# A change to a kernel

A Trainium2 kernel in raw Bass. Each change is traced through the code before it is run; then its result is given, and at the end why.

## The inputs

From the reference program:

~~~python
D_MODEL = 1024
BATCH = 1
SEQ = 512
DEPTH = 2
N_MIXERS = 2
N_NSA_LAYERS = (DEPTH + 1) // 2
N_RG_LAYERS = DEPTH // 2
EPS = 1e-6
NSA_HEADS = 16
NSA_GROUPS = 4
NSA_HPG = NSA_HEADS // NSA_GROUPS
HEAD_DIM = 64
CMP_STRIDE = 16
CMP_BLOCK = 2 * CMP_STRIDE
CMP_HIDDEN = 256
SEL_BLOCK = 64
SEL_TOP_N = 8
WINDOW = 512
Q_BLOCK = 128
N_BRANCH = 3
Q_DIM = NSA_HEADS * HEAD_DIM
KV_DIM = NSA_GROUPS * HEAD_DIM
NSA_IN = Q_DIM + 6 * KV_DIM + N_BRANCH * NSA_HEADS
RNN_WIDTH = 1408
RNN_BLOCKS = 16
RNN_BLOCK_W = RNN_WIDTH // RNN_BLOCKS
CONV_WIDTH = 4
RG_C = 8.0
FFN_HIDDEN = ((8 * D_MODEL // 3 + 255) // 256) * 256
N_ATTN_LAYERS = (DEPTH + 1) // 2
N_RWKV_LAYERS = DEPTH // 2
DA_HEADS = 8
DA_HEAD_DIM = D_MODEL // (2 * DA_HEADS)
DA_QBLOCK = 128
RMS_EPS = 1e-5
RW_HEAD = 64
RW_HEADS = D_MODEL // RW_HEAD
RW_DECAY_LORA = max(32, int(round(1.8 * D_MODEL ** 0.5 / 32)) * 32)
RW_AAA_LORA = max(32, int(round(1.8 * D_MODEL ** 0.5 / 32)) * 32)
RW_GN_EPS = 64e-5
def setup_inputs(seed=0):
    out = dict(first_inputs(seed))
    for name, value in second_inputs(seed + 1).items():
        if name != "x":
            out[name + "_2"] = value
    return out
def setup_inputs(seed=0):
    import zlib
    import numpy as np
    out = dict(_drawn_inputs(seed))
    spreads = {}
    factors = {'nsa_cmp_pos': 3.14,
     'nsa_q_gain': 5.862,
     'nsa_k_gain': 5.378,
     'rg_b_a': 8.0,
     'rg_b_x': 8.0,
     'attn_subln_g_2': 6.655,
     'rw_w1_2': 8.0,
     'rw_w2_2': 8.0,
     'rw_a0_2': 5.053,
     'rw_k_k_2': 7.627,
     'rw_k_a_2': 5.778,
     'rw_lnx_g_2': 21.73,
     'rw_lnx_b_2': 25.229,
     'moe_rg_b_2': 4.776,
     'moe_re_b_2': 6.945}
    for name, (base, spread) in spreads.items():
        noise = np.random.default_rng([zlib.crc32(name.encode()), seed]).standard_normal(out[name].shape)
        drawn = base * np.exp(spread * noise) if base else spread * noise
        out[name] = __import__('jax').numpy.asarray(drawn.astype(out[name].dtype))
    for name, factor in factors.items():
        out[name] = (out[name] * factor).astype(out[name].dtype)
    return out
~~~

## The kernel

This version passes the check below. Parts that the changes do not touch are left out, as marked.

~~~python
import math
from contextlib import ExitStack
import concourse.bass as bass
from concourse import mybir
F32 = mybir.dt.float32
F32R = mybir.dt.float32r
BF16 = mybir.dt.bfloat16
I32 = mybir.dt.int32
U32 = mybir.dt.uint32
P = 128
SEQ = 512
D = 1024
KD = D // P
# ... lines 14 to 28 left out
        self.eng, self.sem, self.n, self.base = eng, sem, 0, None
# ... lines 30 to 62 left out
class EarlyWeights:
    def __init__(self, B, name, st, kt, cols, loads, tile=None, head=0, second=False, side="left"):
        self.B, self.head = B, head
        self.w = st.enter_context(B.nc.sbuf_tensor(name + "_w0", [P, kt, cols], F32, side=side)) if tile is None else tile
        self.loaded = B.sem(name + "_w0_loaded")
        self.loads = loads(self.w, 0)
        self.second = None
        if second:
            self.second = st.enter_context(B.nc.sbuf_tensor(name + "_w1", [P, kt, cols], F32))
            self.second_loaded = B.sem(name + "_w1_loaded")
            self.second_loads = loads(self.second, 1)
        if head:
            self.hi = st.enter_context(B.nc.sbuf_tensor(name + "_h0", [P, head, cols], F32R, side=side))
            self.lo = st.enter_context(B.nc.sbuf_tensor(name + "_l0", [P, head, cols], F32R, side=side))
            self.head_hi, self.head_lo = B.sem(name + "_head_hi"), B.sem(name + "_head_lo")
    def take_high(self, act):
        act.wait_ge(self.loaded, 16 * len(self.loads))
        self.B.nc.scalar.activation(self.hi[:], self.w[:, 0:self.head], self.B.ACT.Copy).then_inc(self.head_hi, 1)
    def take_low(self, dve):
        dve.wait_ge(self.head_hi, 1)
        self.B.nc.vector.tensor_tensor(self.lo[:], self.w[:, 0:self.head], self.hi[:].bitcast(F32), self.B.ALU.subtract).then_inc(self.head_lo, 1)
    def load(self, sp):
        for dst, src in self.loads:
            sp.dma_start(dst, src).then_inc(self.loaded, 16)
        if self.second is not None:
            for dst, src in self.second_loads:
                sp.dma_start(dst, src).then_inc(self.second_loaded, 16)
def dense(B, name, n, tiles, kt, kp, width, loads, x, act_body=None, dve_body=None, unrolled=False, xhi=None, xlo=None, is_split=False, pool_body=None, dve_head=None, norm=None, early=None, sp_tail=None, slots=None, coming=None):
    nc, ACT, ALU = B.nc, B.ACT, B.ALU
    with ExitStack() as st:
        if slots is None:
            w2 = st.enter_context(nc.sbuf_tensor(name + "_w", [kp, 2, kt, tiles * width], F32))
            slots = (w2[:, 0], w2[:, 1])
        whi = st.enter_context(nc.sbuf_tensor(name + "_whi", [kp, 2, kt, tiles * width], F32R))
        wlo = st.enter_context(nc.sbuf_tensor(name + "_wlo", [kp, 2, kt, tiles * width], F32R))
        if xhi is None:
            xhi = st.enter_context(nc.sbuf_tensor(name + "_xhi", [kp, kt, SEQ], F32R))
        if xlo is None:
            xlo = st.enter_context(nc.sbuf_tensor(name + "_xlo", [kp, kt, SEQ], F32R))
# ... lines 102 to 107 left out
        head = early.head if early else 0
# ... lines 109 to 112 left out
        ahead = early is not None and early.second is not None
# ... lines 114 to 165 left out
        def _(act):
# ... lines 167 to 195 left out
            elif not is_split:
                for k in range(kt):
                    if between and k == head:
                        rest_high()
                    nc.scalar.activation(xhi[:, k], x[:, k], ACT.Copy).then_inc(x_hi_done, 1)
            def shifted():
                if norm:
                    for k in range(kt):
                        norm.shift(act, k, xhi[:, k]).then_inc(x_hi_done, 1)
# ... lines 205 to 210 left out
        def _(dve):
# ... lines 212 to 217 left out
            def body(i, slot, r):
# ... lines 219 to 227 left out
                else:
                    dve.wait_ge(hi_done, i + 1)
                    nc.vector.tensor_tensor(wlo[:, slot], slots[slot], whi[:, slot].bitcast(F32), ALU.subtract).then_inc(lo_done, 1)
# ... lines 231 to 240 left out
            elif not is_split:
                for k in range(kt):
# ... lines 243 to 245 left out
                    nc.vector.tensor_tensor(xlo[:, k], x[:, k], xhi[:, k].bitcast(F32), ALU.subtract).then_inc(x_split, 1)
            def split():
                if norm:
                    norm.ready_to_scale(dve)
                    for k in range(kt + 1):
                        if k < kt:
                            norm.scale(dve, k)
                        if k:
                            dve.wait_ge(x_hi_done, k)
                            norm.remainder(k - 1, xlo[:, k - 1], xhi[:, k - 1]).then_inc(x_split, 1)
# ... lines 256 to 262 left out
        last = B.nc.tensor.matmul(out[c * 32:(c + 1) * 32, 0:P], B.ones_d[:, 0:32], src[:, c * P:(c + 1) * P], start=(k == 0), stop=(k == KD - 1))
# ... lines 264 to 266 left out
        last = B.nc.tensor.matmul(out[:, c * P:(c + 1) * P], B.ident[:, 32 * c:32 * c + 1].broadcast_to([P, P]), rows, start=True, stop=True)
    return last
class RmsModulate:
    def __init__(self, B, name, st, gain, layer, part, scaled, rstd, summed_early=False):
        nc = B.nc
        self.summed_early = summed_early
        self.B, self.gain, self.layer, self.part, self.t, self.rstd = B, gain, layer, part, scaled, rstd
# ... lines 274 to 281 left out
        B = self.B
# ... lines 283 to 285 left out
        B = self.B
# ... lines 287 to 289 left out
        B = self.B
# ... lines 291 to 301 left out
        B = self.B
# ... lines 303 to 305 left out
        B = self.B
# ... lines 307 to 309 left out
        B, ALU = self.B, self.B.ALU
        B.nc.vector.scalar_tensor_tensor(out=self.coef[:], in0=B.modT[:, self.layer, self.part + 1], scalar=1.0,
                                         in1=B.cols(self.gain, self.layer * KD, KD), op0=ALU.add, op1=ALU.mult).then_inc(self.coef_ready, 1)
# ... lines 313 to 319 left out
        B, ALU = self.B, self.B.ALU
        B.nc.vector.scalar_tensor_tensor(out=self.t[:, k], in0=B.xT[:, k], scalar=self.coef[:, k:k + 1], in1=self.ps[:],
                                         op0=ALU.mult, op1=ALU.mult).then_inc(self.scaled, 1)
    def remainder(self, k, xlo, xhi):
        B, ALU = self.B, self.B.ALU
        return B.nc.vector.scalar_tensor_tensor(out=xlo, in0=self.t[:, k], scalar=B.modT[:, self.layer, self.part, k:k + 1],
                                                in1=xhi.bitcast(F32), op0=ALU.add, op1=ALU.subtract)
def constants(B, norm, early):
    nc, A = B.nc, B.A
    ACT, ALU = B.ACT, B.ALU
    with ExitStack() as st:
        ps = st.enter_context(nc.psum_tensor("c_ps", [P, 7, 512], F32))
        xrow = st.enter_context(nc.sbuf_tensor("c_xrow", [P, TC, D], F32))
        vrow = st.enter_context(nc.sbuf_tensor("c_vrow", [P, NV, P], F32))
        modw = st.enter_context(nc.sbuf_tensor("c_modw", [P, KD, 2 * D], F32))
        modrow = st.enter_context(nc.sbuf_tensor("c_modrow", [P, 512], F32))
        m_loaded = [B.sem(f"c_m_loaded{k}") for k in range(KD)]
        cond_ready, m_summed, m_rowed, m_turned, vec_ready = (B.sem("c_" + s) for s in ("cond_ready", "m_summed", "m_rowed", "m_turned", "vec_ready"))
        ones_ready = B.sem("c_ones_ready")
        psM, psR = ps[:, 6], ps[:, 0]
# ... lines 340 to 345 stand in the diff
        B.vec = {}
        dmas = []
        for tile, rows in enumerate(B.vector_rows):
            at = 0
            for name, ap, n, width in rows:
                dmas.append((vrow[at:at + n, tile, 0:width], ap))
                if name in B.upper_copies:
                    dmas.append((vrow[at:at + n, tile, width:2 * width], ap))
# ... lines 354 to 367 left out
        def _(dve):
            nc.vector.memset(vrow[:], 0.0).then_inc(masks_zero, 1)
            nc.vector.memset(B.ones_d[:], 1.0 / D).then_inc(ones_ready, 1)
# ... lines 371 to 393 left out
        def _(act):
            act.dma_start(xrow[:], A["x"].rearrange("b (c p) d -> p (b c) d", p=P)).then_inc(x_loaded, 16)
            w = A["ada_w"][0].rearrange("(k p) n -> p k n", p=P)
            for k in range(KD):
                act.dma_start(modw[:, k], w[:, k, 0:2 * D]).then_inc(m_loaded[k], 16)
# ... lines 399 to 468 left out
def add_mixed(B, layer, part, tiles=2):
# ... lines 470 to 476 left out
def ffn(B, layer, next_weights=None):
    nc, A, ACT, ALU = B.nc, B.A, B.ACT, B.ALU
    w_in = A["ffn_w_in"][layer].rearrange("(k p) n -> p k n", p=P)
    w_out = A["ffn_w_out"][layer].rearrange("(k p) n -> p k n", p=P)
    KF = FFN // P
    with ExitStack() as st:
        with ExitStack() as s2:
            normed = s2.enter_context(nc.sbuf_tensor(f"ffn{layer}_normed", [P, KD, SEQ], F32))
            rstd = s2.enter_context(nc.sbuf_tensor(f"ffn{layer}_rstd", [P, SEQ], F32))
        hhi = st.enter_context(nc.sbuf_tensor(f"ffn{layer}_hhi", [P, KF, SEQ], F32R))
        hlo = st.enter_context(nc.sbuf_tensor(f"ffn{layer}_hlo", [P, KF, SEQ], F32R))
        came = st.enter_context(nc.sbuf_tensor(f"ffn{layer}_came", [P, 2 * KD * 2 * P], F32))
        in_slots = tuple(came[:, q * KD * 2 * P:(q + 1) * KD * 2 * P].rearrange("p (k n) -> p k n", k=KD) for q in range(2))
        out_first = came[:, 0:KF * P].rearrange("p (k n) -> p k n", k=KF)
        out_loads = lambda w, i: [(w[:, :, :], w_out[:, :, bass.ds(i * P, P)])]
        early = EarlyWeights(B, f"ffn{layer}_out", st, KF, P, out_loads, out_first, head=KD)
        with ExitStack() as s2:
            xhi = s2.enter_context(nc.sbuf_tensor(f"ffn{layer}_xhi", [P, KD, SEQ], F32R))
            xlo = s2.enter_context(nc.sbuf_tensor(f"ffn{layer}_xlo", [P, KD, SEQ], F32R))
            norm = RmsModulate(B, f"n2_{layer}", s2, "norm2_g", layer, 3, normed, rstd[:])
            gated = s2.enter_context(nc.sbuf_tensor(f"ffn{layer}_silu", [P, 2, SEQ], F32))
            h = gated
            h_chain = B.sem(f"ffn{layer}_h_chain")
            def loads(w, i):
                return [(w[:, :, 0:P], w_in[:, :, bass.ds(i * P, P)]),
                        (w[:, :, P:2 * P], w_in[:, :, bass.ds(i * P + FFN, P)])]
            def product(dve, i, slot, ps):
                nc.vector.tensor_tensor(h[:, slot], gated[:, slot], ps[:, 1], ALU.mult).then_inc(h_chain, 1)
                dve.wait_ge(h_chain, i * 2 + 1)
                row = lambda T: T[:, bass.ds(i, 1)].rearrange("p o t -> p (o t)")
                nc.vector.tensor_copy(row(hhi), h[:, slot]).then_inc(h_chain, 1)
                dve.wait_ge(h_chain, i * 2 + 2)
                nc.vector.tensor_tensor(row(hlo), h[:, slot], row(hhi).bitcast(F32), ALU.subtract)
            dense(B, f"ffn{layer}_in", KF, 2, KD, P, P, loads, None,
                  act_body=lambda i, slot, ps: nc.scalar.activation(gated[:, slot], ps[:, 0], ACT.Silu),
                  dve_body=product, xhi=xhi, xlo=xlo, norm=norm, sp_tail=early.load, slots=in_slots, coming=early)
        out_second = st.enter_context(nc.sbuf_tensor(f"ffn{layer}_out_w1", [P, KF, P], F32))
        coming = next_weights() if next_weights else None
        dense(B, f"ffn{layer}_out", KD, 1, KF, P, P,
              out_loads, None, dve_body=add_mixed(B, layer, 5, tiles=1), xhi=hhi, xlo=hlo, is_split=True, early=early, slots=(out_first, out_second[:]),
              sp_tail=coming.load if coming else None, coming=coming)
def nsa(B):
    nc, A, ACT, ALU = B.nc, B.A, B.ACT, B.ALU
# ... lines 520 to 530 left out
    with ExitStack() as st:
# ... lines 532 to 539 left out
        early = EarlyWeights(B, "nsa_in", x_scope, KD, 2 * P, loads, head=7)
        constants(B, norm, early)
        xhi = x_scope.enter_context(nc.sbuf_tensor("nsa_xhi", [P, KD, SEQ], F32R))
        xlo = x_scope.enter_context(nc.sbuf_tensor("nsa_xlo", [P, KD, SEQ], F32R))
        wg = x_scope.enter_context(nc.sbuf_tensor("nsa_wg", [P, KD, 48], F32))
        w2 = x_scope.enter_context(nc.sbuf_tensor("cp_w2", [P, 2, 2, HD], F32))
# ... lines 546 to 560 left out
        with ExitStack() as s2:
# ... lines 562 to 576 left out
            def rows(v, s):
# ... lines 578 to 772 left out
        ohi = st.enter_context(nc.sbuf_tensor("nsa_ohi", [P, KD, SEQ], F32R))
        olo = st.enter_context(nc.sbuf_tensor("nsa_olo", [P, KD, SEQ], F32R))
        w_out = A["nsa_w_out"][0]
        wo = w_out.rearrange("(a h n d) m -> h d a n m", a=2, h=2, n=4)
        def out_loads(w, i):
            return [(w[h * HD:(h + 1) * HD, 4 * a:4 * a + 4], wo[h, :, a, :, bass.ds(i * 256, 256)]) for h in range(2) for a in range(2)]
        out_first = st.enter_context(nc.sbuf_tensor("nsa_out_w2", [P, KD, 256], F32))
        early = EarlyWeights(B, "nsa_out", st, KD, 256, out_loads, head=KD // 2, second=True)
        nsa_attention(B, projT, kz, kcz, vnat, vcz, gates, ohi, olo, early)
        dense(B, "nsa_out", 4, 2, KD, P, P, out_loads, None, dve_body=add_mixed(B, 0, 2), xhi=ohi, xlo=olo, is_split=True, early=early, slots=(out_first[:], early.second[:]))
def nsa_attention(B, projT, kz, kcz, vnat, vcz, gates, ohi, olo, early):
    nc, A, ACT, ALU = B.nc, B.A, B.ACT, B.ALU
    X = mybir.AxisListType.X
    UNITS = [(it, i, b) for it in range(8) for i in range(TC) for b in range(2)]
    U = len(UNITS)
    PARTS = [(0, p) for p in range(2, 6)] + [(1, p) for p in range(2)]
# ... lines 789 to 791 left out
        sb = lambda name, shape, dt=F32: st.enter_context(nc.sbuf_tensor("na_" + name, shape, dt))
# ... lines 793 to 1023 left out
def rg_lru(B):
    nc, A, ACT, ALU = B.nc, B.A, B.ACT, B.ALU
# ... lines 1026 to 1029 left out
    with ExitStack() as st:
        yhi = st.enter_context(nc.sbuf_tensor("rg_yhi", [P, KR, SEQ], F32R))
        ylo = st.enter_context(nc.sbuf_tensor("rg_ylo", [P, KR, SEQ], F32R))
        came = st.enter_context(nc.sbuf_tensor("rg_came", [P, KD * 2 * P], F32))
        out_loads = lambda w, i: [(w[:, :, :], w_out[:, :, bass.ds(i * P, P)])]
        early = EarlyWeights(B, "rg_out", st, KR, P, out_loads, came[:, 0:KR * P].rearrange("p (k n) -> p k n", k=KR))
# ... lines 1036 to 1040 left out
        xhi = yhi[:, 0:KD]
        xlo = ylo[:, 0:KD]
# ... lines 1043 to 1104 left out
        with ExitStack() as s2:
# ... lines 1106 to 1126 left out
            def _(sp):
                early.load(sp)
                for m in range(2 * KD):
                    if m >= 2:
                        sp.wait_ge(m_summed, m - 1)
                    sp.dma_start(modw[:, m % 2], ada_w[:, m // 2, (1 + m % 2) * 2 * D:(2 + m % 2) * 2 * D]).then_inc(m_loaded[m % 2], 16)
# ... lines 1133 to 1255 left out
        scope.close()
        dense(B, "rg_out", KD, 1, KR, P, P,
              out_loads, None, dve_body=add_mixed(B, 1, 2, tiles=1), xhi=yhi, xlo=ylo, is_split=True, early=early)
ALPHA = (2 * 2) ** 0.25
def add_deepnorm(B):
    nc, ALU = B.nc, B.ALU
    def body(dve, i, slot, ps):
        x = B.xT[:, bass.ds(i * 2, 2)]
        return nc.vector.scalar_tensor_tensor(out=x, in0=x, scalar=ALPHA, in1=ps, op0=ALU.mult, op1=ALU.add)
    return body
def qkv_loads(B):
# ... lines 1267 to 1279 stand in the diff
    LAMBDA_INIT = 0.8 - 0.6 * math.exp(0.0)
    SC = HD ** -0.5
    N = KD * TC
    LAST = TC - 1
    with ExitStack() as st:
        ohi = st.enter_context(nc.sbuf_tensor("da_ohi", [P, KD, SEQ], F32R))
        olo = st.enter_context(nc.sbuf_tensor("da_olo", [P, KD, SEQ], F32R))
        out_loads = lambda w, i: [(w[:, :, :], w_o[:, :, bass.ds(i * 256, 256)])]
        early = EarlyWeights(B, "da_out", st, KD, 256, out_loads, head=KD // 2)
        with ExitStack() as s2:
# ... lines 1290 to 1316 left out
            def _(sp):
# ... lines 1318 to 1320 left out
                sp.dma_start(spare, zero[:].unsqueeze(1).broadcast_to([P, (ROOM - EXPERTS) * BLK // P, D])).then_inc(cleared, 16)
# ... lines 1322 to 1389 left out
            def _(act):
# ... lines 1391 to 1411 left out
                def take_out(n):
                    act.wait_ge(o_turned, n + 1)
                    nc.scalar.activation(ohi[:, n], psV[:].rearrange("p i q -> p (i q)"), ACT.Copy, scale=gain).then_inc(hi_taken, 1)
# ... lines 1415 to 1440 left out
            def _(dve):
# ... lines 1442 to 1505 left out
                variances(1)
                factors(1)
                for n in range(4, KD):
                    scale(n)
# ... lines 1510 to 1525 stand in the diff
    X = mybir.AxisListType.X
    y_dram = B.y_dram
    KH = HID // P
    with ExitStack() as st:
        sb = lambda s, name, shape, dt=F32: s.enter_context(nc.sbuf_tensor(N + name, shape, dt))
# ... lines 1531 to 1540 stand in the diff
            ids = sb(s2, "ids", [P, TC], I32)
            idsf = sb(s2, "idsf", [P, TC])
            before = sb(s2, "before", [P, P])
            g4 = sb(s2, "g4", [P, 3, TC, GROUPS])
            g1 = sb(s2, "g1", [P, 10, TC])
            sel = sb(s2, "sel", [P, TC, GROUPS, EPG])
            e8 = sb(s2, "e8", [P, 5, TC, EPG])
            pick = sb(s2, "pick", [P, 3, TC, GROUPS, EPG])
            e32 = sb(s2, "e32", [P, 4, EXPERTS])
            blocks = sb(s2, "blocks", [P, EXPERTS], I32)
            ahead = sb(s2, "ahead", [P, TC, EXPERTS])
# ... lines 1552 to 1557 left out
            hT = scratch[:, KD * BLK:KD * BLK + P]
# ... lines 1559 to 1562 left out
            sq = (room[:, 0, 0:SEQ], room[:, 1, 0:SEQ])
            mean, rstd = room[:, 2, 0:P], room[:, 2, P:2 * P]
            ps = s2.enter_context(nc.psum_tensor(N + "ps", [P, 8, 512], F32))
            psM, psV, psX = ps[:, 0], ps[:, 1], ps[:, 6, 0:D // 4]
            psLT = [ps[q * HD:q * HD + GROUPS + EXPERTS, 2, 0:SEQ // 2] for q in range(2)]
            psL = [ps[:, bank, 0:2 * HD].rearrange("p (c n) -> p c n", c=2) for bank in (3, 0)]
            psR, psC = (ps[:, b, 0:TC * EXPERTS].rearrange("p (c e) -> p c e", c=TC) for b in (0, 1))
            psG, psU, psGU, psY = ps[:, 3, 0:P], ps[:, 3, P:2 * P], ps[:, 3, 0:2 * P], ps[:, 5, 0:D // 4]
            summed, mean_taken, averaged, centred, squared, varied, rooted, inverted, spreaded = (B.sem(N + s) for s in (
                "summed", "mean_taken", "averaged", "centred", "squared", "varied", "rooted", "inverted", "spreaded"))
            scaled, normed, logits_summed, logits_taken = (B.sem(N + s) for s in ("scaled", "normed", "logits_summed", "logits_taken"))
# ... lines 1574 to 1580 stand in the diff
            gu_done = B.sem(N + "gu_done")
            all_stored = B.sem(N + "all_stored")
            x_ready, silu_done, h_made, h_ready, down_done, y_taken = (B.sem(N + s) for s in (
                "x_ready", "silu_done", "h_made", "h_ready", "down_done", "y_taken"))
            block = s2.enter_context(nc.Block())
            key, higher, keyT, blocksT = (sel[:].rearrange("p c g e -> p (c g e)")[:, 32 * i:32 * i + 32] for i in range(4))
            turn, turnT, later, over = (L[:].rearrange("p c n -> p (c n)")[:, 32 * i:32 * i + 32] for i in range(4))
            psRank, psBegin, psPlan = ps[:, 3, 128:160], ps[:, 3, 160:192], ps[0:1, 3, 192:256]
            FIXED = UNITS // PARTS + 1
            def end_of(eng, q, top=MAXB):
# ... lines 1591 to 1603 left out
                return pairs
            @block.sync
            def _(sp):
                w_gu, w_down = A["moe_w_gu_2"], A["moe_w_down_2"]
# ... lines 1608 to 1620 stand in the diff
                sp.wait_ge(plan_ready, 1)
                for u in range(UNITS, PARTS * EXPERTS):
                    q, part = (u - UNITS) // PARTS, (u - UNITS) % PARTS
                    if u % PARTS == 0:
                        e = expert_at(sp, u // PARTS)
# ... lines 1626 to 1628 left out
                    load(u, e if u // PARTS >= FIXED else u // PARTS)
# ... lines 1630 to 1638 left out
            def _(pe):
# ... lines 1640 to 1667 left out
                for c in range(TC):
                    rows = slice(HD * (c // 2), HD * (c // 2) + GROUPS + EXPERTS)
# ... lines 1670 to 1679 left out
                nc.tensor.matmul(psRank, B.ones[0:EXPERTS], higher[0:EXPERTS], start=True, stop=True).then_inc(rank_summed, 1)
                pe.wait_ge(placed, 1)
                nc.tensor.matmul(psBegin, blocksT[0:EXPERTS, 0:1].broadcast_to([EXPERTS, P]), later[0:EXPERTS], start=True, stop=True).then_inc(begin_summed, 1)
                pe.wait_ge(order_ready, 1)
                nc.tensor.matmul(psPlan[:, 0:EXPERTS], over[0:EXPERTS, 0:1], higher[0:EXPERTS], start=True, stop=True)
                nc.tensor.matmul(psPlan[:, EXPERTS:], idsf[0:EXPERTS, 0:1], higher[0:EXPERTS], start=True, stop=True).then_inc(plan_summed, 1)
                def gather(n):
                    for c in range(TC):
                        for j in range(4):
                            last = nc.tensor.matmul(psX[j * BLK:(j + 1) * BLK].rearrange("p (q n) -> p q n", q=2), hot[:, c],
                                                    rows_of(c)[:, j::4], start=(c == 0), stop=(c == TC - 1))
                    last.then_inc(x_gathered, 1)
# ... lines 1692 to 1704 stand in the diff
                    last.then_inc(gu_done, 1)
                    pe.wait_ge(hot_ready, b + 2)
                    gather(b + 1)
                    pe.wait_ge(y_taken, b + 1)
                    unit_here(2)
# ... lines 1710 to 1716 stand in the diff
                pe.wait_ge(hot_ready, 1)
                gather(0)
                pe.wait_ge(plan_ready, 1)
                for e in range(EXPERTS):
# ... lines 1721 to 1724 left out
                pe.wait_ge(down_done, end_of(pe, EXPERTS - 1))
# ... lines 1726 to 1729 left out
            def _(act):
# ... lines 1731 to 1744 left out
                for q in range(2):
                    nc.scalar.activation(LT[q * HD:q * HD + GROUPS + EXPERTS], psLT[q], ACT.Copy).then_inc(logits_taken, 1)
                for u in range(2 * TC):
                    c, q = u // 2, u % 2
                    act.wait_ge(x_turned, u + 1)
                    nc.scalar.activation(rows_of(c)[:, 4 * q:4 * q + 4].rearrange("p g (k i) -> p g k i", k=KH),
                                         ps[:, 4 + u % 4].rearrange("p (g i k) -> p g k i", g=4, k=KH), ACT.Copy).then_inc(x_taken, 1)
# ... lines 1752 to 1755 left out
                def gate_and_store(b, s, j):
# ... lines 1757 to 1761 left out
                    nc.scalar.activation(y[:, s], psY, ACT.Copy).then_inc(y_taken, 1)
                    act.wait_ge(y_taken, b + 2)
                    for q in range(4):
                        rows = y_dram[:, q * 256:(q + 1) * 256].rearrange("(b t) n -> t b n", t=BLK)[:, bass.ds(b, 1)].rearrange("t o n -> t (o n)")
                        act.dma_start(rows, y[q * BLK:(q + 1) * BLK, s]).then_inc(y_stored[s], 16)
# ... lines 1767 to 1772 left out
            def _(dve):
# ... lines 1774 to 1783 left out
                V.tensor_copy(cur[:], iota[:, 0:BLK]).then_inc(cur_ready, 1)
# ... lines 1785 to 1805 left out
                V.tensor_tensor(g4[:, 0], lg, wide(g1[:, 0], GROUPS), ALU.subtract).then_inc(g_shifted, 1)
# ... lines 1807 to 1824 left out
                head, some = slice(0, EXPERTS), slice(FIXED, EXPERTS)
# ... lines 1826 to 1829 left out
                V.tensor_tensor(higher[head], keyT[head], key[head], ALU.is_gt).then_inc(keyed, 1)
# ... lines 1831 to 1840 left out
                V.tensor_tensor(later[head], turn[head], turnT[head], ALU.is_gt).then_inc(placed, 1)
# ... lines 1842 to 1853 left out
                def make_hot(n):
                    dve.wait_ge(cur_ready, n + 1)
                    V.tensor_tensor(hot2[:], cur[:].unsqueeze(1).unsqueeze(1).broadcast_to([P, 2, TC, BLK]),
                                    destf[:].rearrange("p (k c) -> p k c", k=2).unsqueeze(3).broadcast_to([P, 2, TC, BLK]), ALU.is_equal).then_inc(hot_compared, 1)
                    dve.wait_ge(hot_compared, n + 1)
                    V.tensor_tensor(hot[:], hot2[:, 0], hot2[:, 1], ALU.add).then_inc(hot_ready, 1)
                    V.tensor_scalar(cur[:], cur[:], float(BLK), None, ALU.add).then_inc(cur_ready, 1)
                make_hot(0)
                V.transpose(over[head], e32[head, 3])
                V.scalar_tensor_tensor(out=higher[head], in0=turnT[head], scalar=float(FIXED), in1=iof[head, head], op0=ALU.add, op1=ALU.is_equal).then_inc(order_ready, 1)
                dve.wait_ge(plan_summed, 1)
                V.tensor_copy(plan[:], psPlan).then_inc(plan_ready, 1)
                def turn_x(n):
                    dve.wait_ge(x_gathered, n + 1)
                    V.transpose(scratch[:, 0:KD * BLK], psX).then_inc(x_ready, 1)
# ... lines 1869 to 1878 left out
                link(V.tensor_tensor(gate[:, 1], gate[:, 0], g1[:, 6], ALU.mult))
                def gate_and_turn(b, s, j):
# ... lines 1881 to 1884 left out
                    V.transpose(hT, h).then_inc(h_ready, 1)
                    turn_x(b + 1)
                    make_hot(b + 2)
                each_pair(dve, gate_and_turn)
# ... lines 1889 to 1894 stand in the diff
    nc, ACT, ALU = B.nc, B.ACT, B.ALU
    with ExitStack() as st:
        sb = lambda name, shape: st.enter_context(nc.sbuf_tensor(N + "e_" + name, shape, F32))
        yg, sq, done = sb("yg", [P, 2, TC, D]), sb("sq", [P, D]), sb("done", [P, TC, D])
        gain, bias = sb("gain", [P, D]), sb("bias", [P, D])
        scaled_ident, gate_diag = sb("scaled_ident", [P, P]), sb("gate_diag", [P, TC, P])
        total, less, spare, root, rstd = (sb(x, [P, TC]) for x in ("total", "less", "spare", "root", "rstd"))
        ps = st.enter_context(nc.psum_tensor(N + "e_ps", [P, TC, D], F32))
        got = [[B.sem(f"{N}e_got{k}{c}") for c in range(TC)] for k in range(2)]
        rows_loaded, ident_ready, diag_ready, weighed, summed, centre_ready, squared, rooted, inverted, gained, scaled, biased, x_ordered, finished, stored = (
            B.sem(N + "e_" + x) for x in ("rows_loaded", "ident_ready", "diag_ready", "weighed", "summed", "centre_ready", "squared", "rooted", "inverted", "gained", "scaled", "biased", "x_ordered", "finished", "stored"))
# ... lines 1906 to 1908 left out
        def _(pool):
            for c in range(TC):
                for k in range(2):
                    nc.gpsimd.indirect_dma_start(out=yg[:, k, c], out_offset=None, in_=y_dram,
                                                 in_offset=bass.IndirectOffsetOnAxis(ap=dest[:, k, c:c + 1].bitcast(U32), axis=0)).then_inc(got[k][c], 16)
# ... lines 1914 to 1917 left out
        def _(sp):
            for T, name in ((gain, "ln2_g_2"), (bias, "ln2_b_2")):
                sp.dma_start(T[:], B.A[name][1:2, :].broadcast_to([P, D])).then_inc(rows_loaded, 16)
# ... lines 1921 to 1948 left out
        def _(act):
# ... lines 1950 to 1952 left out
            for c in range(TC):
# ... lines 1954 to 1958 left out
                nc.scalar.activation(one(root, c), one(spare, c), ACT.Sqrt, scale=1.0 / D, bias=B.eps_ln[:, 0:1]).then_inc(rooted, 1)
# ... lines 1960 to 1964 left out
        def _(dve):
            nc.vector.tensor_scalar(scaled_ident[:], B.ident[:], ALPHA, None, ALU.mult).then_inc(ident_ready, 1)
            for c in range(TC):
                nc.vector.tensor_scalar(gate_diag[:, c], B.ident[:], one(gate[:, 0], c), None, ALU.mult).then_inc(diag_ready, 1)
            def join(c):
# ... lines 1970 to 1974 left out
                nc.vector.tensor_scalar(one(less, c), one(total, c), -1.0 / D, None, ALU.mult).then_inc(centre_ready, 1)
# ... lines 1976 to 1997 left out
NCH = SEQ // CH
DECAY = math.exp(-0.5)
def rwkv_operands(B, dest, gate, AR, K, Bt, Vn, bonus, scale, l_dram, xt_dram, x_dram):
    nc, A, ACT, ALU = B.nc, B.A, B.ACT, B.ALU
# ... lines 2002 to 2008 left out
    with ExitStack() as st:
        sb = lambda s, name, shape, dt=F32: s.enter_context(nc.sbuf_tensor("ro_" + name, shape, dt))
# ... lines 2011 to 2013 left out
        ring = part(0, 3).rearrange("p (q n) -> p q n", q=3)
# ... lines 2015 to 2024 left out
        xhi, xlo = sb(st, "xhi", [P, KD, SEQ], F32R), sb(st, "xlo", [P, KD, SEQ], F32R)
# ... lines 2026 to 2049 left out
        PQ = KD // 2
# ... lines 2051 to 2323 left out
        def _(pool):
            for c in range(TC):
                for k in range(2):
                    nc.gpsimd.indirect_dma_start(out=yg[:, k, c], out_offset=None, in_=B.y_dram,
                                                 in_offset=bass.IndirectOffsetOnAxis(ap=dest[:, k, c:c + 1].bitcast(U32), axis=0)).then_inc(got[k][c], 16)
# ... lines 2329 to 2332 left out
            for u in range(KD):
# ... lines 2334 to 2336 left out
                nc.gpsimd.tensor_tensor(K[:, u], K[:, u], e[:, u % 2, 1], ALU.mult).then_inc(decayed, 1)
        @block.vector
        def _(dve):
# ... lines 2340 to 2343 left out
            def weigh_row(c):
                dve.wait_ge(x_taken, c + 1)
                dve.wait_ge(got[0][c], 16)
                nc.vector.scalar_tensor_tensor(out=yg[:, 0, c], in0=yg[:, 0, c], scalar=one(gate[:, 0], c), in1=xrow[:, c], op0=ALU.mult, op1=ALU.add).then_inc(weighed, 1)
            def join_row(c):
# ... lines 2349 to 2353 left out
                nc.vector.tensor_scalar(one(less, c), one(total, c), -1.0 / D, None, ALU.mult).then_inc(centre_ready, 1)
# ... lines 2355 to 2371 left out
            def split_tiles(q):
                for k in range(KD + 1):
# ... lines 2374 to 2377 left out
                    if k:
                        n = ORDER.index(q) * KD + k - 1
                        dve.wait_ge(x_hi_done, q * KD + k)
                        nc.vector.tensor_tensor(xlo[:, k - 1], ring[:, n % 3], xhi[:, k - 1].bitcast(F32), ALU.subtract).then_inc(x_split, 1)
            def take_key(u):
# ... lines 2383 to 2386 left out
                nc.vector.tensor_tensor(K[:, u], proj[:, u % 2], t[:, u % 2], ALU.mult).then_inc(k_taken, 1)
# ... lines 2388 to 2428 left out
            for s in range(STEPS):
# ... lines 2430 to 2466 left out
                    dve.wait_ge(decayed, KD)
                    next(first)
                    next(first)
                if q == VAL and u in (3, 4, 5):
# ... lines 2471 to 2483 stand in the diff
        mixed, R = AR[:, 0], AR[:, 1]
        At = mixed
        bonus = sb(st, "bonus", [P, KD, 2, NCH // 2])
        scale = sb(st, "scale", [P, KD, NCH])
        l_dram = [nc.dram_tensor(f"wkv_l{g}", (P, NCH, KD // 2, CH), F32, kind="Internal").ap() for g in range(2)]
        xt_dram = [nc.dram_tensor(f"wkv_xt{g}", (P, 1024), F32, kind="Internal").ap() for g in range(2)]
        x_dram = [nc.dram_tensor(f"wkv_x{g}", (P, 1024), F32, kind="Internal").ap() for g in range(2)]
        rwkv_operands(B, dest, gate, AR, K, Bt, Vn, bonus, scale, l_dram, xt_dram, x_dram)
        B.recycle()
        mixed_g = sb(st, "mixed_g", [P, KD, SEQ])
        tmp = sb(st, "wkv_tmp", [P, 2, 1024])
        g_w1 = tmp[:].rearrange("p a n -> p (a n)")[:, 0:KD * 160].rearrange("p (k n) -> p k n", n=160)
        wkv(B, AR, K, Bt, Vn, scale, l_dram, xt_dram, x_dram, bonus, mixed_g, tmp, g_w1)
        B.recycle()
        def out_loads(wt, i):
            return [(wt[:, :, :], w_o[:, :, bass.ds(i * 256, 256)])]
# ... lines 2500 to 2508 stand in the diff
    gate, y = AR[:, 0], AR[:, 1].rearrange("p u (c d) -> p u c d", d=HD)
    yg = K[:].rearrange("p u (c d) -> p u c d", d=HD)
    over_d = lambda T: T.unsqueeze(2).broadcast_to([P, NCH, HD])
    with ExitStack() as st:
        sb = lambda name, shape: st.enter_context(nc.sbuf_tensor("rwy_" + name, shape, F32))
        sums, rstd, gain = sb("sums", [P, 2, KD, NCH]), sb("rstd", [P, KD, NCH]), sb("gain", [P, KD, HD])
        sq = sb("sq", [P, 2, NCH, HD])
        w2, hid = sb("w2", [RP, 2, D]), sb("hid", [RP, 2, SEQ])
# ... lines 2517 to 2519 left out
        sem = lambda name: B.sem("rwy_" + name)
# ... lines 2521 to 2560 left out
        def _(act):
# ... lines 2562 to 2574 left out
            def take_gate(u):
                act.wait_ge(produced, u + 1)
                nc.scalar.activation(gate[:, u], psO[:, u % 2], ACT.Copy).then_inc(gate_taken, 1)
            for u in range(KD + 4):
# ... lines 2579 to 2582 left out
                if u >= 4:
                    act.wait_ge(gated, u - 3)
                    nc.scalar.activation(ohi[:, u - 4], gate[:, u - 4], ACT.Copy).then_inc(hi_done, 1)
# ... lines 2586 to 2631 left out
def load_blocks(B, sp, l_dram, Ls, loaded):
    H = 32
    for e in range(2):
        for b in range(2):
            at = e * HD + b * H
            src = l_dram[at:at + H, :, :, b * H:(b + 1) * H].rearrange("t c m s -> (c m) t s")
            sp.dma_start(Ls[at:at + H, 0:H * H].rearrange("p (t s) -> p t s", s=H), src).then_inc(loaded, 16)
def inverses(B, dve, Ls, XTs, Xs, tmp, solve_sem, loaded, solved):
# ... lines 2640 to 2669 left out
    L, X = square(Ls), square(XTs)
# ... lines 2671 to 2710 left out
def wkv(B, AR, K, Bt, Vn, scale, l_dram, xt_dram, x_dram, bonus, mixed_g, tmp, g_w1):
    nc, ACT, ALU = B.nc, B.ACT, B.ALU
    A, R = 0, 1
    PQ, N = 4, 2 * NCH
# ... lines 2715 to 2719 left out
    with ExitStack() as st:
        sb = lambda name, shape: st.enter_context(nc.sbuf_tensor("wkv_" + name, shape, F32))
# ... lines 2722 to 2732 left out
        sem = lambda name: B.sem("wkv_" + name)
# ... lines 2734 to 2795 left out
        def _(pe):
# ... lines 2797 to 2848 left out
            def ahead(n, part):
# ... lines 2850 to 2949 left out
                if n < NCH - 2:
                    next(second, None)
def more_stages(B):
    return [
# ... lines 2954 to 2961 stand in the diff
    B.nc, B.A, B.out = nc, A, out
    B.ACT, B.ALU = mybir.ActivationFunctionType, mybir.AluOpType
    held = []
    def sem(name):
        held.append(nc.alloc_semaphore(name))
        return held[-1]
    B.sem = sem
    def recycle():
        nc.clear_and_free_semaphores(list(held))
        held.clear()
        nc.all_engine_barrier()
    B.recycle = recycle
    def rows(name, ap, n, width=P):
# ... lines 2975 to 2988 left out
    B.upper_copies = ("nsa_q_gain", "nsa_k_gain")
    B.vector_rows = [t0, t1, t2, t3, [flat("ada_b")]]
    def cols(name, start=0, n=None):
# ... lines 2992 to 2995 left out
    B.cols = cols
    B.gate_col = lambda layer, part, k: B.modT[:, layer, part, bass.ds(k, 1)]
    with ExitStack() as st:
        def sb(name, shape, dt=F32):
            return st.enter_context(nc.sbuf_tensor(name, shape, dt))
        B.xT = sb("xT", [P, KD, SEQ])
        B.ident = sb("ident", [P, P])
        B.ones_d = sb("ones_d", [P, P])
        B.ones_p = sb("ones_p", [P, P])
        B.ones = sb("ones", [P, P])
        B.head_mean = sb("head_mean", [P, P])
        B.causal = sb("causal", [P, P])
        B.ident_b = sb("ident_b", [P, P], BF16)
        B.causal_b = sb("causal_b", [P, P], BF16)
        B.cmp_mask_b = sb("cmp_mask_b", [P, TC, 32], BF16)
        B.half_in = sb("half_in", [P, 12, 24])
        B.half_out = B.ident[0:24, 0:24].rearrange("r (u h) -> r u h", h=2).unsqueeze(3).broadcast_to([24, 12, 2, HD])
        B.vecT = sb("vecT", [P, NV * P])
        B.cond = sb("cond", [P, KD])
        B.modT = sb("modT", [P, 2, 6, KD])
        B.wr = sb("wr", [P, 2, KD, GROUPS + EXPERTS])
        B.br = sb("br", [1, 2, GROUPS + EXPERTS])
        B.eps_rms = sb("eps_rms", [P, 1])
        B.eps_ln = sb("eps_ln", [P, 1])
        B.eps_gn = sb("eps_gn", [P, 1])
# ... lines 3021 to 3042 left out
    arrays, A = {}, {}
# ... lines 3044 to 3046 left out
        A[name] = nc.dram_tensor(f"in_{name}", a.shape, _mybir.dt.from_np(a.dtype), kind="ExternalInput").ap()
# ... lines 3048 to 3051 left out
~~~

## The check

Each version is built for the chip and then run in the instruction-level simulator with its race detector on. The run must end, and the outputs must be finite and agree with the reference within bounds. A version can fail by a data race, a semaphore race, a deadlock, NaN or inf, wrong values, a read of memory that it has not written, or a refusal by the build. The simulator fills memory that was never written with NaN and refuses most reads of bytes that still belong to an earlier tile.

## Change 1, to the kernel above

~~~diff
--- before.py
+++ after.py
@@ -340,6 +340,7 @@
         x_loaded, v_first, v_loaded = B.sem("x_loaded"), B.sem("v_first"), B.sem("v_loaded")
         B.cmp_mask = st.enter_context(nc.sbuf_tensor("c_cmp_mask", [P, TC, 32], F32))
         B.router_loaded = nc.alloc_semaphore("router_loaded")
+        B.ahead_loaded = [nc.alloc_semaphore(f"ahead_loaded{u}") for u in range(AHEAD)]
         B.y_dram = nc.dram_tensor("expert_rows", (ROOM * BLK, D), F32, kind="Internal").ap()
         pool_chain, turned, taken, masks_zero = B.sem("c_pool_chain"), B.sem("c_turned"), B.sem("c_taken"), B.sem("c_masks_zero")
         block = st.enter_context(nc.Block())
@@ -1267,13 +1268,26 @@
     w_qkv = B.A["attn_w_qkv_2"][0].rearrange("(k p) n -> p k n", p=P)
     return lambda w, i: [(w[:, :, :], w_qkv[:, :, bass.ds(i * 256, 256)])]
 def ffn_and_attention(B):
-    with ExitStack() as right:
-        held = []
-        def qkv_weights():
-            held.append(EarlyWeights(B, "da_in", right, KD, 256, qkv_loads(B), head=2, side="right"))
-            return held[0]
-        ffn(B, 1, qkv_weights)
-        diff_attention(B, held[0], right)
+    right = B.right = ExitStack()
+    held = []
+    def qkv_weights():
+        held.append(EarlyWeights(B, "da_in", right, KD, 256, qkv_loads(B), head=2, side="right"))
+        return held[0]
+    ffn(B, 1, qkv_weights)
+    diff_attention(B, held[0], right)
+GROUPS, EPG = 4, 8
+EXPERTS = GROUPS * EPG
+HID = D // 2
+BLK = 32
+MAXB = EXPERTS + 2 * SEQ // BLK
+ROOM = MAXB + 4
+UNITS = 10
+PARTS = 3
+AHEAD = 2
+def ask_gate_and_up(B, sp, layer, ahead):
+    for u in range(AHEAD):
+        rows = B.A["moe_w_gu_2"][layer][bass.ds(0, 1), u * HID:(u + 1) * HID].rearrange("o (p k) n -> p (o k n)", p=P)
+        sp.dma_start(ahead[u].rearrange("p k n -> p (k n)"), rows).then_inc(B.ahead_loaded[u], 16)
 def diff_attention(B, early_in, right):
     nc, A, ACT, ALU = B.nc, B.A, B.ACT, B.ALU
     w_o = A["attn_w_o_2"][0].rearrange("(k p) n -> p k n", p=P)
@@ -1510,16 +1524,11 @@
                 early.take_low(dve)
                 for n in range(4, KD):
                     take_low(n)
+        right.enter_context(nc.sbuf_tensor("da_past_ahead", [P, 120], F32, side="right"))
+        units = right.enter_context(nc.sbuf_tensor("da_moe_units", [P, AHEAD, HID // P, D], F32, side="right"))
+        B.ahead = [units[:, u] for u in range(AHEAD)]
         dense(B, "da_out", KD // 2, 2, KD, P, P,
-              out_loads, None, dve_body=add_deepnorm(B), xhi=ohi, xlo=olo, is_split=True, early=early)
-GROUPS, EPG = 4, 8
-EXPERTS = GROUPS * EPG
-HID = D // 2
-BLK = 32
-MAXB = EXPERTS + 2 * SEQ // BLK
-ROOM = MAXB + 4
-UNITS = 10
-PARTS = 3
+              out_loads, None, dve_body=add_deepnorm(B), xhi=ohi, xlo=olo, is_split=True, early=early, sp_tail=lambda sp: ask_gate_and_up(B, sp, 0, B.ahead))
 def norm_moe(B, layer, gain, bias, mixer=None):
     nc, A, ACT, ALU = B.nc, B.A, B.ACT, B.ALU
     N = f"moe{layer}_"
@@ -1531,10 +1540,11 @@
         gate = sb(st, "gate", [P, 2, TC])
         dest = sb(st, "dest", [P, 2, TC], I32)
         plan = sb(st, "plan", [1, 2 * EXPERTS], I32)
-        sb(st, "to_edge", [P, 40])
+        sb(st, "to_edge", [P, 48 if layer else 40])
         with ExitStack() as s2:
-            ring = sb(s2, "ring", [P, UNITS, KH, D])
-            room = ring[:, UNITS - 1]
+            ring = sb(s2, "ring", [P, UNITS - AHEAD, KH, D])
+            room = ring[:, UNITS - AHEAD - 1]
+            unit = lambda u: B.ahead[u % UNITS] if u % UNITS < AHEAD else ring[:, u % UNITS - AHEAD]
             L = sb(s2, "L", [P, TC, GROUPS + EXPERTS])
             iota = sb(s2, "iota", [P, P], I32)
             iof = sb(s2, "iof", [P, P])
@@ -1574,7 +1584,8 @@
             x_turned, x_taken, logits_done, chain_sem, pool_chain = (B.sem(N + s) for s in ("x_turned", "x_taken", "logits_done", "chain", "pool_chain"))
             g_shifted, g_exped, e_shifted, e_exped, picked, ranked = (B.sem(N + s) for s in ("g_shifted", "g_exped", "e_shifted", "e_exped", "picked", "ranked"))
             cur_ready, hot_compared, hot_ready, x_gathered, plan_ready = (B.sem(N + s) for s in ("cur_ready", "hot_compared", "hot_ready", "x_gathered", "plan_ready"))
-            loaded = [B.sem(f"{N}loaded{u}") for u in range(UNITS)]
+            loaded = B.ahead_loaded + [B.sem(f"{N}loaded{u}") for u in range(AHEAD, UNITS)]
+            loaded_by = lambda u: 16 * (u // UNITS + 1 + (layer * len(range(u % UNITS, PARTS * EXPERTS, UNITS)) if u % UNITS < AHEAD else 0))
             keyed, rank_summed, placed, begin_summed, order_ready, plan_summed = (B.sem(N + s) for s in (
                 "keyed", "rank_summed", "placed", "begin_summed", "order_ready", "plan_summed"))
             y_stored = [B.sem(f"{N}y_stored{s}") for s in range(2)]
@@ -1608,13 +1619,13 @@
                 def load(u, e):
                     part = u % PARTS
                     if part == 2:
-                        place = ring[:, u % UNITS].rearrange("p (a m) n -> p a (m n)", a=2)
+                        place = unit(u).rearrange("p (a m) n -> p a (m n)", a=2)
                         rows = w_down[layer][bass.ds(e, 1)].rearrange("o (a p m) n -> p (o a) (m n)", a=2, p=P)
                     else:
-                        place = ring[:, u % UNITS].rearrange("p k n -> p (k n)")
+                        place = unit(u).rearrange("p k n -> p (k n)")
                         rows = w_gu[layer][bass.ds(e, 1), part * HID:(part + 1) * HID].rearrange("o (p k) n -> p (o k n)", p=P)
                     sp.dma_start(place, rows).then_inc(loaded[u % UNITS], 16)
-                for u in range(UNITS - 1):
+                for u in range(AHEAD, UNITS - 1):
                     load(u, u // PARTS)
                 sp.wait_ge(normed, KD)
                 load(UNITS - 1, FIXED - 1)
@@ -1692,13 +1703,13 @@
                 def expert_block(b, e):
                     def unit_here(part):
                         u = PARTS * e + part
-                        pe.wait_ge(loaded[u % UNITS], (u // UNITS + 1) * 16)
+                        pe.wait_ge(loaded[u % UNITS], loaded_by(u))
                     pe.wait_ge(x_ready, b + 1)
                     unit_here(0)
                     for k in range(KD):
                         if k == KH:
                             unit_here(1)
-                        cols = ring[:, (PARTS * e + k // KH) % UNITS, k % KH].rearrange("p (g a j n) -> p j g a n", g=2, a=2, j=4)
+                        cols = unit(PARTS * e + k // KH)[:, k % KH].rearrange("p (g a j n) -> p j g a n", g=2, a=2, j=4)
                         for j in range(4):
                             last = nc.tensor.matmul(psGU[j * BLK:(j + 1) * BLK].rearrange("p (g a n) -> p g a n", g=2, a=2), xbT[:, k], cols[:, j],
                                                     start=(k == 0), stop=(k == KD - 1))
@@ -1710,7 +1721,7 @@
                     pe.wait_ge(h_ready, b + 1)
                     for k in range(KH):
                         for j in range(4):
-                            last = nc.tensor.matmul(psY[j * BLK:(j + 1) * BLK], hT[:, k * BLK:(k + 1) * BLK], ring[:, (PARTS * e + 2) % UNITS, k, j * 256:(j + 1) * 256],
+                            last = nc.tensor.matmul(psY[j * BLK:(j + 1) * BLK], hT[:, k * BLK:(k + 1) * BLK], unit(PARTS * e + 2)[:, k, j * 256:(j + 1) * 256],
                                                     start=(k == 0), stop=(k == KH - 1))
                     last.then_inc(down_done, 1)
                 pe.wait_ge(x_taken, 2 * TC)
@@ -1889,6 +1900,7 @@
         if layer:
             combine_and_store(B, N, y_dram, dest, gate)
             return
+        B.right.close()
         B.recycle()
         mixer(B, dest, gate)
 def combine_and_store(B, N, y_dram, dest, gate):
@@ -2471,13 +2483,18 @@
                     next(first)
             for _ in first:
                 pass
-def rwkv(B, dest, gate):
+def rwkv_and_experts(B, dest, gate):
+    with ExitStack() as st:
+        AR = st.enter_context(B.nc.sbuf_tensor("rw_AR", [P, 2, KD, SEQ], F32))
+        rwkv(B, dest, gate, AR)
+        B.recycle()
+        norm_moe(B, 1, "ln1_g_2", "ln1_b_2")
+def rwkv(B, dest, gate, AR):
     nc, A, ACT, ALU = B.nc, B.A, B.ACT, B.ALU
     w_o = A["rw_w_o_2"][0].rearrange("(k p) n -> p k n", p=P)
     with ExitStack() as st:
         sb = lambda s, name, shape, dt=F32: s.enter_context(nc.sbuf_tensor("rw_" + name, shape, dt))
         pb = lambda s, name, shape: s.enter_context(nc.psum_tensor("rw_" + name, shape, F32))
-        AR = sb(st, "AR", [P, 2, KD, SEQ])
         K = sb(st, "K", [P, KD, SEQ])
         Bt = sb(st, "B", [P, KD, SEQ])
         Vn = sb(st, "Vn", [P, KD, NCH, HD])
@@ -2500,9 +2517,10 @@
         ohi, olo = sb(st, "ohi", [P, KD, SEQ], F32R), sb(st, "olo", [P, KD, SEQ], F32R)
         quarters = lambda T: T[:].rearrange("p k c -> p (k c)").rearrange("p (s k c) -> p s k c", s=2, c=256)
         early = EarlyWeights(B, "rw_out", st, KD, 256, out_loads, tile=quarters(Bt)[:, 0], head=KD // 2)
+        B.ahead = [AR[:, u].rearrange("p (k a) n -> p k (a n)", a=2) for u in range(AHEAD)]
         rwkv_result(B, AR, K, Vn, bonus, mixed_g, g_w1, ohi, olo, early)
         dense(B, "rw_out", KD // 2, 2, KD, P, P, out_loads, None, dve_body=add_deepnorm(B), xhi=ohi, xlo=olo, is_split=True, early=early,
-              slots=(quarters(K)[:, 0], quarters(K)[:, 1]))
+              slots=(quarters(K)[:, 0], quarters(K)[:, 1]), sp_tail=lambda sp: ask_gate_and_up(B, sp, 1, B.ahead))
 def rwkv_result(B, AR, K, Vn, bonus, mixed_g, g_w1, ohi, olo, early):
     nc, A, ACT, ALU = B.nc, B.A, B.ACT, B.ALU
     RP, PQ = 80, KD // 2
@@ -2954,8 +2972,7 @@
         lambda: rg_lru(B),
         B.recycle,
         lambda: ffn_and_attention(B),
-        lambda: norm_moe(B, 0, "ln1_g_2", "ln1_b_2", rwkv),
-        lambda: norm_moe(B, 1, "ln1_g_2", "ln1_b_2"),
+        lambda: norm_moe(B, 0, "ln1_g_2", "ln1_b_2", rwkv_and_experts),
     ]
 def build(nc, A, out):
     B = Build()
~~~

### Trace

1. The hunks, in order.
- `constants`: two semaphores `B.ahead_loaded`, taken by `nc.alloc_semaphore`, so outside `held`.
- `ffn_and_attention`: `right` becomes `B.right`, with no `with`. Constants move up, `AHEAD = 2` is added, and `ask_gate_and_up` loads units 0 and 1 of expert 0.
- `diff_attention`: `da_past_ahead` [P,120] and `da_moe_units` [P,2,4,1024] on the right side; an `sp_tail` on `da_out`.
- `norm_moe`: `to_edge` is 48 wide for layer 1; `ring` has 8 slots; `room` is slot 7; `unit(u)` is new.
- `loaded` is redefined and `loaded_by` is new.
- `load` uses `unit(u)`; the first loop starts at 2.
- Two TensorE hunks use `unit` and `loaded_by`.
- `B.right.close()` precedes `B.recycle()`.
- `rwkv_and_experts` owns `AR`, recycles, then calls layer 1.
- `B.ahead` becomes views of `AR`; an `sp_tail` on `rw_out`.
- The stage list is shortened.

2. Slot map. `unit(0)`, `unit(1)` are `B.ahead[0]`, `B.ahead[1]`. `unit(2)` is `ring[:, 0]`, `unit(9)` is `ring[:, 7]`, `unit(10)` is `B.ahead[0]` again, and `unit(95)` is `ring[:, 3]`. Does `room` still sit under the unit that loads late? `room = ring[:, 7]` equals `unit(9)`, and `sp.wait_ge(normed, KD)` still stands before `load(UNITS - 1, FIXED - 1)`. `range(AHEAD, UNITS - 1)` covers units 2 to 8, slots 0 to 6, none of them `room`.

3. Contents of the early loads. `ask_gate_and_up` takes expert 0, rows `u * HID:(u + 1) * HID`, pattern `"o (p k) n -> p (o k n)"`. The old `load(0, 0)` and `load(1, 0)` had `part` 0 and 1 with that same pattern. The source is 512 rows over 128 partitions, 4 × 1024 floats each. The destination `units[:, u]` is [P,4,1024]. For layer 1, `AR[:, u]` is [P,8,512], and `"p (k a) n -> p k (a n)", a=2` gives [P,4,1024], contiguous. Both sides are F32, so no cast is asked of the SP queue. As a `part == 2` target (u = 20), `"p (a m) n -> p a (m n)"` gives [P,2,2048], the shape that a ring slot gives.

4. Semaphore counts, layer 0. `len(range(0, 96, 10))` = 10 and `len(range(1, 96, 10))` = 10. With `layer` 0 the extra term is 0: `loaded_by(0)` = 16, `loaded_by(10)` = 32, `loaded_by(90)` = 160, `loaded_by(91)` = 160. Increments on `ahead_loaded[0]`: one from `ask_gate_and_up`, and nine from the loop `range(UNITS, PARTS * EXPERTS)` at u = 10, 20, …, 90. The total is 160, which matches the last wait. That loop has static bounds, so all nine loads are issued.

5. Counts, layer 1. `recycle` clears only `held`, so the two semaphores keep 160. `loaded_by(0)` = 16 × (0 + 1 + 10) = 176, reached by the early load. `loaded_by(90)` = 16 × 20 = 320 = 160 + 16 + 9 × 16. For slots 2 to 9 the semaphores are fresh: `loaded_by(2)` = 16, `loaded_by(95)` = 160. These need to start at zero, and the `B.recycle()` calls before `norm_moe(B, 1, ...)` clear and free the earlier ones.

6. Can a wait be met by the wrong DMA? The Trainium skill, "DMA: Bandwidth & Descriptors", warns that two DMAs in flight on one semaphore can fill each other's count. Each slot has its own semaphore. A reload at u = 10 comes after `sp.wait_ge(plan_ready, 1)` and lines 1626 to 1628. Those lines, which hold any wait before a slot is reused, are left out. They are unchanged, and `unit` keeps the period of 10. Across layers: 160 must be complete before the early load of layer 1. TensorE waits for 160 on both at `e` = 30 (u = 90 and 91). Between the two stand several `all_engine_barrier` calls and the whole of `rwkv`. The first wait on 176 lies after one more `recycle`. No printed wait can be met by two different increments.

7. Can `e` be a runtime value in `unit(PARTS * e + ...)`? `u % UNITS < AHEAD` and the list index need a Python integer. The old line `loaded[u % UNITS]` indexed a Python list with `u = PARTS * e + part`, and the caller is `for e in range(EXPERTS)`. So `e` is static and the conditional resolves at trace time.

8. The overwrite of `AR`. In `rwkv_result`, `gate, y = AR[:, 0], AR[:, 1]...`, and ScalarE reads `gate[:, u - 4]` into `ohi`, after `act.wait_ge(gated, u - 3)`. Can the early load land on `gate` or `y` while they are read? The load is issued in the `sp_tail` of the next block, `rw_out`. The weight slots of that block are `quarters(K)`, and its matmul inputs are `ohi`, `olo`; `AR` is not an operand there. Its weight reloads wait on progress of `dense`, whose matmuls consume `ohi` and `olo`, both derived from `gate`. The position of `sp_tail` in the SP body (114 to 165) is left out. The name and the use in `ffn` support this reading: there `sp_tail=early.load` overwrites `out_first`, which aliases `in_slots`, so the tail has to follow the slot readers.

9. Lifetime of the right side. `diff_attention` receives `right`; whether it closes that stack before line 1510 is left out. An `ExitStack` accepts new entries after `close()`. `units` stays allocated through `norm_moe` layer 0 and is freed at `B.right.close()`, after `s2` has ended and before `recycle`. The left stack still holds `gate`, `dest`, `plan`, so the release order per side is kept. Could `units` reuse bytes that are still read? If the `da_in` tiles were freed, their readers belong to blocks before `da_out`; otherwise the bytes lie beyond them.

10. Space. `units` takes 2 × 4 × 1024 × 4 = 32768 bytes, plus 480. `ring` drops from 163840 to 131072 bytes, so layer 0 is net +480. If the `da_in` tiles (8192 + 2048 + 2048 + 8192 bytes) stayed live, 20480 more would count. In layer 1, `AR` adds 32768 and the ring loses 32768; `gate`, `dest`, `plan` and `to_edge` of layer 0 stay live, 32 + 32 + 256 + 160 = 480 bytes before padding, plus 32 for the wider pad. In `da_out`: `ohi`, `olo` 32768, early 16384, `w2`, `whi`, `wlo` 49152, `units` 33248, about 131 KiB with room beside `xT`. The totals for `norm_moe` cannot be formed, since several tiles are left out. `combine_and_store` runs after `s2` frees the 128 KiB ring, which covers `AR`.

11. First reads. TensorE reads `B.ahead[0]` after `unit_here(0)` and `B.ahead[1]` after `unit_here(1)` at `k == KH`. Both were written under the names `da_moe_units` or `rw_AR` by the early DMA. Expert 0 is below `FIXED` = 4, so its identity is static and the early choice `bass.ds(0, 1)` is right.

12. Weighing. Indices, shapes and semaphore totals agree for both layers. No printed line yields a certain fault. The riskiest new access is the early DMA into `AR`, closed by its place in the tail of `rw_out`, behind work that depends on `ohi` and `olo`; its later read is closed by `pe.wait_ge(loaded[u % UNITS], loaded_by(u))`. Space in `norm_moe` and stale bytes under shifted tiles remain possible but are not shown. The forecast is a pass.

Verdict before the run: it passes the check (chance of passing: 66 in 100).

### Result

The version passed the check. It also gave the right result on a Trainium2 chip.

## Why change 1 passed

A near version read memory that it had not written, or went out of bounds:

~~~text
RuntimeError: Attempt to read data for sbuf tensor moe0_ring (id: 172) accessed memory that's potentially conflicting with
  - da_ring_ahead (line 1529, 
~~~

From that version to this one (the hunks that bear on the fault; 4 others are left out):

~~~diff
--- before.py
+++ after.py
@@ -1269,11 +1269,11 @@
     return lambda w, i: [(w[:, :, :], w_qkv[:, :, bass.ds(i * 256, 256)])]
 def ffn_and_attention(B):
-    with ExitStack() as right:
-        held = []
-        def qkv_weights():
-            held.append(EarlyWeights(B, "da_in", right, KD, 256, qkv_loads(B), head=2, side="right"))
-            return held[0]
-        ffn(B, 1, qkv_weights)
-        diff_attention(B, held[0], right)
+    right = B.right = ExitStack()
+    held = []
+    def qkv_weights():
+        held.append(EarlyWeights(B, "da_in", right, KD, 256, qkv_loads(B), head=2, side="right"))
+        return held[0]
+    ffn(B, 1, qkv_weights)
+    diff_attention(B, held[0], right)
 GROUPS, EPG = 4, 8
 EXPERTS = GROUPS * EPG
@@ -1285,8 +1285,8 @@
 PARTS = 3
 AHEAD = 2
-RING_AT, RING_END, SBUF_END = 44032, 44032 + UNITS * HID * D * 4 // P, 229344
-def ask_gate_and_up(B, sp, layer, place, u, e, sem):
-    rows = B.A["moe_w_gu_2"][layer][bass.ds(e, 1), (u % PARTS) * HID:(u % PARTS + 1) * HID].rearrange("o (p k) n -> p (o k n)", p=P)
-    sp.dma_start(place.rearrange("p k n -> p (k n)"), rows).then_inc(sem, 16)
+def ask_gate_and_up(B, sp, layer, ahead):
+    for u in range(AHEAD):
+        rows = B.A["moe_w_gu_2"][layer][bass.ds(0, 1), u * HID:(u + 1) * HID].rearrange("o (p k) n -> p (o k n)", p=P)
+        sp.dma_start(ahead[u].rearrange("p k n -> p (k n)"), rows).then_inc(B.ahead_loaded[u], 16)
 def diff_attention(B, early_in, right):
     nc, A, ACT, ALU = B.nc, B.A, B.ACT, B.ALU
@@ -1525,12 +1525,9 @@
                 for n in range(4, KD):
                     take_low(n)
-        with ExitStack() as over:
-            over.enter_context(nc.sbuf_tensor("da_past_ring", [P, (SBUF_END - RING_END) // 4], F32, side="right"))
-            ahead = over.enter_context(nc.sbuf_tensor("da_ring_ahead", [P, AHEAD, HID // P, D], F32, side="right"))
-            def ask_ahead(sp):
-                for u in range(AHEAD):
-                    ask_gate_and_up(B, sp, 0, ahead[:, u], u, 0, B.ahead_loaded[u])
-            dense(B, "da_out", KD // 2, 2, KD, P, P,
-                  out_loads, None, dve_body=add_deepnorm(B), xhi=ohi, xlo=olo, is_split=True, early=early, sp_tail=ask_ahead)
+        right.enter_context(nc.sbuf_tensor("da_past_ahead", [P, 120], F32, side="right"))
+        units = right.enter_context(nc.sbuf_tensor("da_moe_units", [P, AHEAD, HID // P, D], F32, side="right"))
+        B.ahead = [units[:, u] for u in range(AHEAD)]
+        dense(B, "da_out", KD // 2, 2, KD, P, P,
+              out_loads, None, dve_body=add_deepnorm(B), xhi=ohi, xlo=olo, is_split=True, early=early, sp_tail=lambda sp: ask_gate_and_up(B, sp, 0, B.ahead))
 def norm_moe(B, layer, gain, bias, mixer=None):
     nc, A, ACT, ALU = B.nc, B.A, B.ACT, B.ALU
@@ -1544,8 +1541,9 @@
         dest = sb(st, "dest", [P, 2, TC], I32)
         plan = sb(st, "plan", [1, 2 * EXPERTS], I32)
-        sb(st, "to_edge", [P, 40])
+        sb(st, "to_edge", [P, 48 if layer else 40])
         with ExitStack() as s2:
-            ring = sb(s2, "ring", [P, UNITS, KH, D])
-            room = ring[:, UNITS - 1 if layer else UNITS - 1 - AHEAD]
+            ring = sb(s2, "ring", [P, UNITS - AHEAD, KH, D])
+            room = ring[:, UNITS - AHEAD - 1]
+            unit = lambda u: B.ahead[u % UNITS] if u % UNITS < AHEAD else ring[:, u % UNITS - AHEAD]
             L = sb(s2, "L", [P, TC, GROUPS + EXPERTS])
             iota = sb(s2, "iota", [P, P], I32)
@@ -1589,5 +1587,4 @@
             loaded = B.ahead_loaded + [B.sem(f"{N}loaded{u}") for u in range(AHEAD, UNITS)]
             loaded_by = lambda u: 16 * (u // UNITS + 1 + (layer * len(range(u % UNITS, PARTS * EXPERTS, UNITS)) if u % UNITS < AHEAD else 0))
-            slot = lambda u: (u + (0 if layer else UNITS - AHEAD)) % UNITS
             keyed, rank_summed, placed, begin_summed, order_ready, plan_summed = (B.sem(N + s) for s in (
                 "keyed", "rank_summed", "placed", "begin_summed", "order_ready", "plan_summed"))
@@ -1713,5 +1710,5 @@
                         if k == KH:
                             unit_here(1)
-                        cols = ring[:, slot(PARTS * e + k // KH), k % KH].rearrange("p (g a j n) -> p j g a n", g=2, a=2, j=4)
+                        cols = unit(PARTS * e + k // KH)[:, k % KH].rearrange("p (g a j n) -> p j g a n", g=2, a=2, j=4)
                         for j in range(4):
                             last = nc.tensor.matmul(psGU[j * BLK:(j + 1) * BLK].rearrange("p (g a n) -> p g a n", g=2, a=2), xbT[:, k], cols[:, j],
@@ -1904,4 +1901,5 @@
             combine_and_store(B, N, y_dram, dest, gate)
             return
+        B.right.close()
         B.recycle()
         mixer(B, dest, gate)
@@ -2486,5 +2484,11 @@
             for _ in first:
                 pass
-def rwkv(B, dest, gate):
+def rwkv_and_experts(B, dest, gate):
+    with ExitStack() as st:
+        AR = st.enter_context(B.nc.sbuf_tensor("rw_AR", [P, 2, KD, SEQ], F32))
+        rwkv(B, dest, gate, AR)
+        B.recycle()
+        norm_moe(B, 1, "ln1_g_2", "ln1_b_2")
+def rwkv(B, dest, gate, AR):
     nc, A, ACT, ALU = B.nc, B.A, B.ACT, B.ALU
     w_o = A["rw_w_o_2"][0].rearrange("(k p) n -> p k n", p=P)
@@ -2492,5 +2496,4 @@
         sb = lambda s, name, shape, dt=F32: s.enter_context(nc.sbuf_tensor("rw_" + name, shape, dt))
         pb = lambda s, name, shape: s.enter_context(nc.psum_tensor("rw_" + name, shape, F32))
-        AR = sb(st, "AR", [P, 2, KD, SEQ])
         K = sb(st, "K", [P, KD, SEQ])
         Bt = sb(st, "B", [P, KD, SEQ])
~~~

The rule comes from the check and the message, not from a skill page: the simulator refuses most reads of bytes that still belong to an earlier tile. Weights loaded early must be read through the tensor the DMA wrote.

The near version loaded into `da_ring_ahead`, freed it with `over`, and read through `ring[:, slot(...)]`, with `slot(0)` = 8 and `slot(1)` = 9 in layer 0. `RING_END` is 44032 + 163840 = 207872, and the pad `da_past_ring` was sized to lay `da_ring_ahead` over those two slots. Units 0 and 1 of expert 0 were loaded there under the name `da_ring_ahead`, not as `moe0_ring`, and the message names exactly that pair. It names no instruction; the reader is likely the first matmul on `cols`. Whether that aliasing works on a chip: not run.

Here `unit` returns `B.ahead[u % UNITS]` for `u % UNITS < AHEAD`, so the matmul reads `da_moe_units` itself, and `B.right.close()` frees it only after `s2` ends. `pe.wait_ge(loaded[u % UNITS], loaded_by(u))` orders the read, but `loaded_by` stands in the near version too and did not prevent the refusal. For layer 1, `rwkv_and_experts` holds `rw_AR` across `norm_moe`; the near version's layer 1 was not reached.

The trace in hindsight. The forecast was right. Step 11 decided it: both units "were written under the names `da_moe_units` or `rw_AR`", and step 9 kept `units` allocated until `B.right.close()`. One figure is false: the `da_out` sum of step 10, 32768 + 16384 + 49152 + 33248 = 131552 bytes, is about 128.5 KiB, not 131 KiB; the forecast does not rest on it. The counts 160, 176 and 320 recount correctly.

Step 12 ranked the overwrite of `AR` as riskiest; the near run failed on tile ownership instead.

Left-out lines carried step 4 (every reload issued), step 6 (reuse waits), step 8 (place of `sp_tail`, argued by analogy with `ffn`) and step 9 (whether `right` closes earlier).

The build settles the space doubt of step 10. The simulator pass settles the race and stale-byte doubts for the check only; the chip gave one right result.

To carry over. When a load moves into an earlier stage, check that the later reader names the tensor the DMA wrote and that its scope stays open until that reader ends. Most reads of those bytes through a new tensor placed at the same address by padding are refused by the simulator, and a semaphore wait before the read does not change that.
